# A change to a kernel

A Trainium2 kernel in Tile. Each change is traced through the code before it is run; then its result is given, and at the end why.

## The inputs

From the reference program:

~~~python
D_MODEL = 1024
BATCH = 1
SEQ = 512
DEPTH = 2
MEM_LEN = 256
GRID_W = 64
CHUNK = 128
Q_BLOCK = 128
EPS = 1e-6
GM_GROUPS = 4
GM_GROUP_DIM = 128
GM_WIDTH = GM_GROUPS * GM_GROUP_DIM
HEAD_DIM = 64
N_Q_HEADS = 8
N_KV_HEADS = 2
Q_PER_KV = N_Q_HEADS // N_KV_HEADS
ATT_WIDTH = N_Q_HEADS * HEAD_DIM
KV_WIDTH = N_KV_HEADS * HEAD_DIM
ROPE_THETA = 10000.0
MIX_WIDTH = GM_WIDTH + ATT_WIDTH
IN_WIDTH = 2 * GM_WIDTH + ATT_WIDTH + 2 * KV_WIDTH
SPLITS = (GM_WIDTH, 2 * GM_WIDTH, 2 * GM_WIDTH + ATT_WIDTH, 2 * GM_WIDTH + ATT_WIDTH + KV_WIDTH)
X_HEADS = 4
X_HEAD_DIM = D_MODEL // X_HEADS
N_EXPERTS = 16
EC_FACTOR = 2
EXPERT_FF = 1024
kernel_name = 'hybrid_gmlp_gqa_ec_encoder'
_drawn_inputs = setup_inputs
def setup_inputs(seed: int = 0) -> dict:
    key = jax.random.key(seed)
    ks = jax.random.split(key, 24)
    def nrm(k, shape, scale):
        return jax.random.normal(k, shape, jnp.float32) * scale
    def gain(k, shape):
        return 1.0 + 0.05 * jax.random.normal(k, shape, jnp.float32)
    L, D = DEPTH, D_MODEL
    return {
        'x': nrm(ks[0], (BATCH, SEQ, D), 1.0),
        'mem': nrm(ks[1], (BATCH, MEM_LEN, D), 1.0),
        'mix_norm_g': gain(ks[2], (L, D)),
        'w_in': nrm(ks[3], (L, D, IN_WIDTH), D ** -0.5),
        'gm_v_norm_g': gain(ks[4], (L, GM_WIDTH)),
        'gm_w_s': nrm(ks[5], (L, GM_GROUPS, CHUNK, CHUNK), CHUNK ** -0.5),
        'gm_b_s': gain(ks[6], (L, GM_GROUPS, CHUNK)),
        'q_norm_g': gain(ks[7], (L, HEAD_DIM)),
        'k_norm_g': gain(ks[8], (L, HEAD_DIM)),
        'branch_norm_g': gain(ks[9], (L, 2, GM_WIDTH)),
        'w_out': nrm(ks[10], (L, MIX_WIDTH, D), MIX_WIDTH ** -0.5),
        'xattn_norm_g': gain(ks[11], (L, D)),
        'mem_norm_g': gain(ks[12], (D,)),
        'xattn_w_q': nrm(ks[13], (L, D, D), D ** -0.5),
        'xattn_w_kv': nrm(ks[14], (L, D, 2 * D), D ** -0.5),
        'xattn_w_o': nrm(ks[15], (L, D, D), D ** -0.5),
        'ffn_norm_g': gain(ks[16], (L, D)),
        'w_router': nrm(ks[17], (L, D, N_EXPERTS), D ** -0.5),
        'w_gate': nrm(ks[18], (L, N_EXPERTS, D, EXPERT_FF), D ** -0.5),
        'w_up': nrm(ks[19], (L, N_EXPERTS, D, EXPERT_FF), D ** -0.5),
        'w_down': nrm(ks[20], (L, N_EXPERTS, EXPERT_FF, D), EXPERT_FF ** -0.5),
        'final_norm_g': gain(ks[21], (D,)),
    }
def setup_inputs(seed=0):
    import zlib
    import numpy as np
    out = dict(_drawn_inputs(seed))
    spreads = {}
    factors = {'xattn_norm_g': 5.971, 'mem_norm_g': 5.861, 'ffn_norm_g': 2.703}
    for name, (base, spread) in spreads.items():
        noise = np.random.default_rng([zlib.crc32(name.encode()), seed]).standard_normal(out[name].shape)
        drawn = base * np.exp(spread * noise) if base else spread * noise
        out[name] = jnp.asarray(drawn.astype(out[name].dtype))
    for name, factor in factors.items():
        out[name] = (out[name] * factor).astype(out[name].dtype)
    return out
~~~

## The kernel

This version passes the check below. Parts that the changes do not touch are left out, as marked.

~~~python
import functools
import itertools
import math
from contextlib import ExitStack
import numpy as np
import concourse.bass as bass
import concourse.mybir as mybir
F32 = mybir.dt.float32
F32R = mybir.dt.float32r
I32 = mybir.dt.int32
BF16 = mybir.dt.bfloat16
AF = mybir.ActivationFunctionType
ALU = mybir.AluOpType
AX = mybir.AxisListType
PSUM = bass.MemoryType.PSUM
P = 128
D = 1024
S = 512
L = 2
M = 256
TT = S // P
KD = D // P
NE = 16
CAP = 64
FF = 1024
NH = 8
EPS = 1e-6
class Pieces:
    def __init__(self, t):
        self.t, self.i = t, 0
    def tile(self, shape, dt, name, tag):
        i, n = self.i, shape[1]
        self.i = (i + n) % self.t.shape[1]
        return self.t[:, i:i + n]
def build(tc, a, out):
# ... lines 36 to 38 left out
    def pool(stack, name, bufs=1, **kw):
        return stack.enter_context(tc.tile_pool(name=name, bufs=bufs, reuse_waits="tile", **kw))
    base = pool(es, "base")
    wk = pool(es, "wk", 2)
    RD, RM = 4, 15
    kvp = pool(es, "kvp", 2, side="right")
    KV_FROM = 3
    ring, spare, loads = [None], [False], [0]
    ps = ent(tc.tile_pool(name="ps", bufs=4, space=PSUM))
    def bank(tag):
        return ps.tile([P, 512], F32, name=tag, tag=tag, bufs=4 if tag == "acc" else 2)
    turn = [0]
    def bank2():
        turn[0] ^= 1
        return bank("ms"[turn[0]])
    def slot(shape, dt, nm):
        loads[0] += 1
        if spare[0] and loads[0] % 8 == 0:
            return kvp.tile(shape, dt, name=nm, tag="k")
        return ring[0].tile(shape, dt, name=nm, tag="w")
    def load(src, b, c):
        t = slot([P, b, c], F32, "w")
        nc.sync.dma_start(t, src)
        return t
    def split_ps(p, hi, lo, col=None):
        if col is None:
            first = nc.scalar.activation(hi, p, AF.Copy)
            nc.vector.tensor_tensor(lo, p, hi.bitcast(F32), op=ALU.subtract)
        else:
            first = nc.scalar.activation(hi, p, AF.Copy, scale=col)
            nc.vector.scalar_tensor_tensor(lo, p, col, hi.bitcast(F32), op0=ALU.mult, op1=ALU.subtract)
        return first
    def mm3(o, lh, ll, rh, rl, start, stop):
        nc.tensor.matmul(o, lh, rh, start=start, stop=False)
        nc.tensor.matmul(o, lh, rl, start=False, stop=False)
        nc.tensor.matmul(o, ll, rh, start=False, stop=stop)
    def sumsq(dst, src, n):
        j = wk.tile([P, 512], BF16, name="junk", bufs=1)
        return nc.scalar.activation(j[:, 0:n], src, AF.Square, accum_out=dst)
    def rstd_from(dst, ssq, n, more=None):
        sh = list(ssq.shape)
        w = max(math.prod(sh[1:]), TT)
        if len(sh) == 2:
            v, t = (wk.tile([P, w], F32, name=nm, tag=f"{nm}{w}")[:, 0:sh[1]] for nm in ("nv", "nt"))
        else:
            v, t = (wk.tile(sh, F32, name=nm, tag=f"{nm}{w}") for nm in ("nv", "nt"))
        vec = nc.vector
        if more is None:
            vec.tensor_scalar(v, ssq, n * EPS, None, op0=ALU.add)
        else:
            vec.scalar_tensor_tensor(v, ssq, n * EPS, more, op0=ALU.add, op1=ALU.add)
        y = dst.bitcast(I32)
        vec.tensor_scalar(y, v.bitcast(I32), 1, None, op0=ALU.arith_shift_right)
        vec.tensor_scalar(y, y, -1, 0x5F3759DF, op0=ALU.mult, op1=ALU.add)
        vec.tensor_tensor(t, dst, dst, op=ALU.mult)
        vec.tensor_tensor(t, t, v, op=ALU.mult)
        vec.scalar_tensor_tensor(t, t, -10 / 3, t, op0=ALU.add, op1=ALU.mult)
        vec.scalar_tensor_tensor(dst, t, 5.0, dst, op0=ALU.add, op1=ALU.mult)
        c = 3 / 8 * n ** 0.5
        vec.scalar_tensor_tensor(t, dst, -9 / 128 * c, dst, op0=ALU.mult, op1=ALU.mult)
        vec.tensor_tensor(t, t, v, op=ALU.mult)
        return vec.scalar_tensor_tensor(dst, t, 1.5 * c, dst, op0=ALU.add, op1=ALU.mult)
    pe = [None]
    def warm(n, after):
        p = bank("acc")
        for _ in range(n):
            nosync(nc.tensor.matmul(p[:, 0:P], ident, ident, start=True, stop=True), after, "fills a wait")
    def x_stats():
        return (wk.tile([P, 2, TT], F32, name="ssq_x", tag="ssq_x"), wk.tile([P, TT], F32, name="r_x", tag="r_x"))
    def half_sumsq(ssq, t, half, src=None):
        return sumsq(ssq[:, half, t:t + 1], (x if src is None else src)[:, t, half * 512:(half + 1) * 512], 512)
    def tsl(t):
        return slice(t * P, (t + 1) * P)
    def nosync(after, before, why):
        tc.add_manual_dep(after.ins, before.ins.name,
                          mybir.DependencyInfo(mybir.DependencyClass.NoSync, mybir.DependencyReason.DATA), reason=why)
    WARM = (12, (2, 1, 1, 1, 1, 1, 1, 1), 4, 3)
    x = base.tile([P, TT, D], F32, name="x")
    xin = a["x"].rearrange("(t p) d -> p t d", p=P)
    nc.sync.dma_start(x[:, 0], xin[:, 0])
    ident = base.tile([P, P], F32, name="ident")
    nc.scalar.dma_start(ident, a["cst"][:, 0:P])
    cols = base.tile([P, 80], F32, name="cols")
    nc.scalar.dma_start(cols, a["cols"])
    rkc = base.tile([P, P + 1], F32, name="rkc")
    earlier, slots = rkc[:, 0:P], rkc[:, P:]
    wrt = base.tile([P, KD, L * NE], F32, name="wrt")
    sel = base.tile([P, L, NE], F32, name="sel")
    ones = base.tile([P, 1], F32, name="ones")
    nc.vector.memset(ones, 1.0)
    ones_b = base.tile([P, 64], BF16, name="ones_b")
    nc.vector.memset(ones_b, 1.0)
    C_MIX, C_XAT, C_FFN, C_BR, C_MEM, C_BS = 0, 16, 32, 48, 64, 72
    def col(base_, l, k):
        return cols[:, base_ + l * 8 + k:base_ + l * 8 + k + 1]
    def x_transposed(hs, t, halves=(0, 1), tag=None):
        for half in halves:
            p = bank(tag) if tag else bank2()
            for kk in range(4):
                k = half * 4 + kk
                nc.tensor.transpose(p[:, tsl(kk)], x[:, t, tsl(k)], ident)
            p3 = p.rearrange("p (k s) -> p k s", k=4)
            last = split_ps(p3, hs[half][0][:, :, tsl(t)], hs[half][1][:, :, tsl(t)])
        return last
    def aT_tiles(aTp):
        return [(aTp.tile([P, 4, S], F32R, name="ah", tag="aT"), aTp.tile([P, 4, S], F32R, name="al", tag="aT"))
                for _ in range(2)]
    def stream(wp, src, c0, width, gain=None):
        kp = 2048 // width
        n = 512 // width
        v = src.rearrange("(k p) c -> p k c", p=P)
        nk = v.shape[1]
        for k0 in range(0, nk, kp):
            wt = load(v[:, k0:k0 + kp, c0:c0 + width], kp, width)
            yield from split_w(wp, wt, k0, gain)
    def split_sb(src, hi, lo, eng):
        nc.scalar.activation(hi, src, AF.Copy)
        eng.tensor_tensor(lo, src, hi.bitcast(F32), op=ALU.subtract)
    def split_w(wp, wt, k0, gain=None, eng=None):
        kp, width = wt.shape[1], wt.shape[2]
        n = 512 // width
        for s0 in range(0, kp, n):
            hi = wp.tile([P, n, width], F32R, name="wh", tag="wh")
            lo = wp.tile([P, n, width], F32R, name="wl", tag="wl")
# ... lines 163 to 168 left out
            yield [(k0 + s0 + i, hi[:, i], lo[:, i]) for i in range(n)]
    def tok_group(wp, tag, aT, src, c0, width, evac, gain=None, post=None, mids=(), by=None, parts=None):
        mids = list(mids)
        banks = [bank(tag) if tag else bank2() for _ in range(TT)]
        nk = src.shape[0] // P
        def mm(part, t):
            for k, wh, wl in part:
                h, lo = aT[k // 4]
                mm3(banks[t][:, 0:width], h[:, k % 4, tsl(t)], lo[:, k % 4, tsl(t)], wh, wl, k == 0, k == nk - 1)
        held = []
# ... lines 179 to 197 left out
        for t in range(TT):
            evac(t, banks[t][:, 0:width])
    mem_src = a["mem"].rearrange("(t p) d -> p t d", p=P)
    def kv_tiles():
        spare[0] = False
        return kvp.tile([P, KD, M], F32, name="KT", tag="k"), kvp.tile([P, 2, D], F32, name="V", tag="k")
    rm = base.tile([P, 2], F32, name="rm")
    def mem_transposed(mem, mTh, mTl, first):
        if first:
            ssm = wk.tile([P, 2, 2], F32, name="ssm")
            for t in range(2):
                for half in range(2):
                    half_sumsq(ssm, t, half, mem)
            rstd_from(rm, ssm[:, 0], D, ssm[:, 1])
        for t in range(2):
            nc.vector.tensor_scalar(mem[:, t], mem[:, t], rm[:, t:t + 1], None, op0=ALU.mult)
        for k2 in range(KD // 2):
            p = bank2()
            for i in range(2):
                for t in range(2):
                    nc.tensor.transpose(p[:, tsl(i * 2 + t)], mem[:, t, tsl(2 * k2 + i)], ident)
            for i in range(2):
                k = 2 * k2 + i
                split_ps(p[:, i * M:(i + 1) * M], mTh[:, k], mTl[:, k], col(C_MEM, 0, k))
    def kv_stream(wp, l, q):
        return stream(wp, a["xattn_w_kv"][l], q * 512, 512)
    def k_group(wp, n, mTs, KT, parts):
        ac = [bank("acc") for _ in range(4)]
        for part in parts:
            for k, wh, wl in part:
                for c in range(4):
                    mm3(ac[c][:, 0:M], wh[:, tsl(c)], wl[:, tsl(c)], mTs[0][:, k], mTs[1][:, k], k == 0, k == KD - 1)
        for c in range(4):
            nc.scalar.copy(KT[:, n * 4 + c], ac[c][:, 0:M])
    def v_group(wp, n, mTs, V, parts):
        ac = [bank("acc") for _ in range(2)]
        for part in parts:
            for k, wh, wl in part:
                for c in range(2):
                    mm3(ac[c], mTs[0][:, k, tsl(c)], mTs[1][:, k, tsl(c)], wh, wl, k == 0, k == KD - 1)
        for c in range(2):
            nc.scalar.copy(V[:, c, n * 512:(n + 1) * 512], ac[c])
    class Final:
        def __init__(self):
            (a01, self.r), (b01, _) = x_stats(), x_stats()
            self.ssq = [a01[:, 0], a01[:, 1], b01[:, 0], b01[:, 1]]
            o = [slot([P, 2, D], F32, "o") for _ in range(2)]
            self.o = [o[t // 2][:, t % 2] for t in range(TT)]
        def load_gain(self):
            self.fg = slot([P, D], F32, "fg")
            nc.sync.dma_start(self.fg, a["fg"])
        def added(self, c0, cw, t):
            i = (0, 512, 768).index(c0)
            sumsq(self.ssq[i][:, t:t + 1], x[:, t, c0:c0 + cw], cw)
            if i == 2 and t in (0, TT - 1):
                self.scale(0 if t == 0 else 1, t + 1)
# ... lines 254 to 268 left out
    for l in range(L):
# ... lines 270 to 277 left out
        at = pool(s1, f"at{l}")
# ... lines 279 to 293 left out
        rows = at.tile([P, 768], F32, name="rows")
        nc.sync.dma_start(rows, a["rows"][:, l])
        wsT = at.tile([P, 4, P], F32, name="wsT")
        nc.sync.dma_start(wsT, a["wsT"][:, l * 4:(l + 1) * 4])
        rp = at.tile([P, 2, 2, TT, 64], F32, name="rp")
# ... lines 299 to 307 left out
        qd = at.tile([P, TT, 8, 64], F32, name="qd", tag="qd")
        kd = at.tile([P, TT, 2, 64], F32, name="kd")
        vv = at.tile([P, TT, P], F32, name="vv")
        sq = wk.tile([P, TT, 10], F32, name="sq")
        def qk_in(src, dst, nh, i, t, ssq):
            r = rx[:, t:t + 1]
            s3 = src.rearrange("p (h d) -> p h d", h=nh)
            raw = at.tile([P, 8, 64], F32, name="raw", tag="rj", bufs=3)[:, 0:nh]
            nc.scalar.activation(raw, s3, AF.Copy, scale=r)
            j = at.tile([P, 8, 64], F32, name="rj", tag="rj", bufs=3)[:, 0:nh]
# ... lines 318 to 321 left out
            t1 = at.tile([P, 8, 64], F32, name="rt", tag="rj", bufs=3)[:, 0:nh]
# ... lines 323 to 329 left out
        def kv_evac(t, b):
            qk_in(b[:, 0:P], kd[:, t], 2, 1, t, sq[:, t, 8:10])
            nc.scalar.activation(vv[:, t], b[:, P:M], AF.Copy, scale=rx[:, t:t + 1])
        banks = [bank2() for _ in range(TT)]
        parts = [[], []]
        def kv_mm(half, t):
            if t == 0:
                for part in split_w(wp, kv_w[half], half * 4, gmix):
                    parts[half] += part
            for k, wh, wl in parts[half]:
                h, lo = hT[half]
                mm3(banks[t][:, 0:256], h[:, k % 4, tsl(t)], lo[:, k % 4, tsl(t)], wh, wl, k == 0, k == KD - 1)
# ... lines 342 to 347 left out
        for half, t in seq:
            nosync(half_sumsq(ssq, t, half), last, "after the transposed tokens")
        rstd_from(rx, ssq[:, 0], D, ssq[:, 1])
        for t in range(TT):
            kv_evac(t, banks[t][:, 0:256])
        def pair_transposed(src, h):
            p = bank("m")
            for t in range(TT):
                nc.tensor.transpose(p[:, tsl(t)], src[:, t, h:h + 2].rearrange("p h d -> p (h d)"), ident)
            return p
        HALF = (slice(0, 64), slice(64, P))
        ks = []
        def k_scaled():
            rk = wk.tile([P, TT, 2], F32, name="rk")
            rstd_from(rk, sq[:, :, 8:10], 64)
            nc.vector.tensor_tensor(kd, kd, rk[:, :, :, None].broadcast_to([P, TT, 2, 64]), op=ALU.mult)
        kp = []
        def k_stack(i):
            if i == 0:
                kp.append(pair_transposed(kd, 0))
            p, own, other = kp[0], HALF[i], HALF[1 - i]
            kh = at.tile([P, S], F32R, name="kh", bufs=2)
            kl = at.tile([P, S], F32R, name="kl", bufs=2)
            split_ps(p[own], kh[own], kl[own])
            nc.scalar.activation(kh[other], p[own], AF.Copy)
            nc.vector.tensor_tensor(kl[other], p[own], kh[own].bitcast(F32), op=ALU.subtract)
            ks.append((kh, kl))
        def rest():
            pass
# ... lines 377 to 379 left out
        qsc = wk.tile([P, TT, 8], F32, name="qsc")
        rstd_from(qsc, sq[:, :, 0:8], 64)
        nqsc = wk.tile([P, TT, 8], F32, name="nqsc")
        nc.vector.tensor_scalar(nqsc, qsc, -0.125, None, op0=ALU.mult)
        nc.vector.tensor_scalar(qsc, qsc, 0.125, None, op0=ALU.mult)
        ath = atp.tile([P, 4, S], F32R, name="ath", tag="a2")
        atl = atp.tile([P, 4, S], F32R, name="atl", tag="a2")
        sqs = at.tile([P, S], F32, name="sqs")
        last_exp = [None]
        def q_stack(h):
            p = pair_transposed(qd, h)
            both = []
            for i in range(2):
                own, other = HALF[i], HALF[1 - i]
                qs = at.tile([P, S], F32R, name="qs", bufs=3)
                nc.scalar.activation(qs[own], p[own], AF.Copy)
                nc.vector.tensor_tensor(qs[other], p[own], qs[own].bitcast(F32), op=ALU.subtract)
                both.append(qs)
            return both
        def probs(h, qs, t):
# ... lines 400 to 403 left out
            m = wk.tile([P, 1], F32, name="m", bufs=4)
            nc.vector.tensor_reduce(m, s, axis=AX.X, op=ALU.max)
            nb = wk.tile([P, 1], F32, name="nb", bufs=4)
            nc.vector.tensor_tensor(nb, m, nqsc[:, t, h:h + 1], op=ALU.mult)
            pt = at.tile([P, S], F32, name="P", bufs=7)
            rs = wk.tile([P, 1], F32, name="rs", bufs=4)
            last_exp[0] = nc.scalar.activation(pt, s, AF.Exp, bias=nb, scale=qsc[:, t, h:h + 1], accum_out=rs)
            ri = wk.tile([P, 1], F32, name="ri", bufs=4)
# ... lines 412 to 414 left out
        def p_transposed(Ps, kt):
            p = bank("m")
            for t in range(TT):
                nc.tensor.transpose(p[:, tsl(t)], Ps[t][:, tsl(kt)], ident)
            o = at.tile([P, S], F32, name="PT", bufs=5)
            nc.scalar.copy(o, p)
            return o
        def pv_step(pv, hp, kt, pair):
            kvh = hp // 2
            for i in range(2):
                nc.tensor.matmul(pv[i * 64:(i + 1) * 64], vv[:, kt, kvh * 64:(kvh + 1) * 64], pair[i],
                                 start=kt == 0, stop=kt == TT - 1)
        def pv_out(pv, hp):
            if hp == 0:
                nc.scalar.activation(sqs, pv, AF.Square)
            else:
                sqt = at.tile([P, S], F32, name="sqt", tag="rj", bufs=3)
                nc.scalar.activation(sqt, pv, AF.Square)
                nc.gpsimd.tensor_tensor(sqs, sqs, sqt, op=ALU.add)
            split_ps(pv, ath[:, hp], atl[:, hp], col(C_BR, l, 4 + hp))
# ... lines 435 to 453 left out
        v = at.tile([P, TT, S], F32, name="v")
        u = at.tile([P, TT, S], F32, name="u", tag="qd")
        ssv = wk.tile([P, TT], F32, name="ssv")
        tok_group(wp, "acc", hT, w_in, 512, 512,
                  lambda t, b: nc.vector.tensor_scalar(v[:, t], b, rx[:, t:t + 1], None, op0=ALU.mult), gmix)
        def gelu(dst, src, **kw):
            g = nc.scalar.activation(dst, src, AF.Gelu_apprx_tanh, **kw)
            nosync(g, last_exp, "one table switch")
# ... lines 462 to 465 left out
        rv = wk.tile([P, TT], F32, name="rv")
# ... lines 467 to 470 left out
        r_at = wk.tile([P, TT], F32, name="r_at")
# ... lines 472 to 475 left out
        def out_proj(tag, pair, r0, n, r, **kw):
            def evac(t, b):
                xs_ = x[:, t, n * 512:(n + 1) * 512]
                nc.vector.scalar_tensor_tensor(xs_, b, r[:, t:t + 1], xs_, op0=ALU.mult, op1=ALU.add)
            tok_group(wp, tag, [pair], a["w_out"][l][r0:r0 + 512], n * 512, 512, evac, **kw)
        ssg = wk.tile([P, TT], F32, name="ssg")
        r_gm = wk.tile([P, TT], F32, name="r_gm")
        gmh = aTp.tile([P, 4, S], F32R, name="gmh", tag="aT")
        gml = aTp.tile([P, 4, S], F32R, name="gml", tag="aT")
# ... lines 485 to 496 left out
        for t in range(TT):
            sumsq(ssg[:, t:t + 1], u[:, t], 512)
        rstd_from(r_gm, ssg, 512)
        s1.close()
        out_proj("acc", (ath, atl), 512, 0, r_at)
        out_proj("acc", (ath, atl), 512, 1, r_at)
        if l == 0:
            mTs = [atp.tile([P, KD, M], F32R, name="mT", tag="a2") for _ in range(2)]
            mem_transposed(load(mem_src, 2, D), *mTs, first=True)
            KT, V = kv_tiles()
        out_proj("acc", (gmh, gml), 0, 0, r_gm)
        s3 = ExitStack()
        xb = pool(s3, f"xb{l}")
        hT = [(aTp.tile([P, 4, S], F32R, name="ah", tag="aT"), aTp.tile([P, 4, S], F32R, name="al", tag="aT")),
              (xb.tile([P, 4, S], F32R, name="ah1", tag="ah1"), xb.tile([P, 4, S], F32R, name="al1", tag="al1"))]
        ssq, rx = x_stats()
        def x1_done(half):
            def f(t):
                x_transposed(hT, t, (half,))
                half_sumsq(ssq, t, half)
            return f
# ... lines 518 to 520 left out
        xsc = wk.tile([P, TT], F32, name="xsc")
        nc.vector.tensor_scalar(xsc, rx, 1.0 / 16.0, None, op0=ALU.mult)
        nxsc = wk.tile([P, TT], F32, name="nxsc")
# ... lines 524 to 527 left out
        qh = xb.tile([P, KD, S], F32R, name="qh")
        ql = xb.tile([P, KD, S], F32R, name="ql")
        def q_group(n):
            ac = [bank("acc") for _ in range(4)]
            for part in stream(wp, a["xattn_w_q"][l], n * 512, 512, (C_XAT, l)):
                for k, wh, wl in part:
                    h, lo = hT[k // 4]
                    for c in range(4):
                        mm3(ac[c], wh[:, tsl(c)], wl[:, tsl(c)], h[:, k % 4], lo[:, k % 4], k == 0, k == KD - 1)
            for c in range(4):
                split_ps(ac[c], qh[:, n * 4 + c], ql[:, n * 4 + c])
        def scores(hp):
            Ps, kk = [], []
            for i in range(2):
                h = 2 * hp + i
                hi = xb.tile([P, 2, M], F32R, name="kh", bufs=2)
                lo = xb.tile([P, 2, M], F32R, name="kl", bufs=2)
                split_ps(KT[:, 2 * h:2 * h + 2], hi, lo)
                kk.append((hi, lo))
            for t in range(TT):
# ... lines 548 to 553 left out
                m = wk.tile([P, 2], F32, name="m2", bufs=4)
                nc.vector.tensor_reduce(m, s.rearrange("p (i m) -> p i m", i=2), axis=AX.X, op=ALU.max)
                nb = wk.tile([P, 2], F32, name="nb2", bufs=4)
                nc.vector.tensor_scalar(nb, m, nxsc[:, t:t + 1], None, op0=ALU.mult)
                pt = xb.tile([P, 2, M], F32, name="P", bufs=8)
                rs = wk.tile([P, 2], F32, name="rs2", bufs=4)
# ... lines 560 to 562 left out
                ri = wk.tile([P, 2], F32, name="ri2", bufs=4)
# ... lines 564 to 576 left out
        for hp, Ps in ((0, P0), (1, P1)):
            oh = aTp.tile([P, 4, S], F32R, name="oh", tag="aT")
            ol = aTp.tile([P, 4, S], F32R, name="ol", tag="aT")
            for i in range(2):
                h = 2 * hp + i
                Vh = xb.tile([P, 2, M], F32R, name="Vh", tag="kh", bufs=2)
                Vl = xb.tile([P, 2, M], F32R, name="Vl", tag="kl", bufs=2)
                split_ps(V[:, :, h * M:(h + 1) * M], Vh, Vl)
                PT = []
                pp = xb.tile([P, 4, S], F32R, name="PT4", tag=("ah1", "al1")[i])
# ... lines 587 to 604 left out
        def o_evac(n):
            def f(t, b):
                w = 256 if n and t == TT - 1 else 512
                for c in range(0, 512, w):
                    xs_ = x[:, t, n * 512 + c:n * 512 + c + w]
                    nc.vector.tensor_tensor(xs_, b[:, c:c + w], xs_, op=ALU.add)
            return f
# ... lines 612 to 615 left out
        lgA = wk.tile([P, TT, NE], F32, name="lgA", bufs=1)
        xt2 = pool(dense, f"x2t{l}", 2)
        x2t = {}
        def x2_transposed(t, half):
            x2t[t, half] = xt2.tile([P, 4, P], F32, name="x2t")
            nq = 2 if half and t == TT - 1 else 1
            w = 4 // nq
            for q in range(nq):
# ... lines 624 to 627 left out
                if nq == 2:
                    dst = wk.tile([P, 1], F32, name="m", bufs=4) if q == 0 else ssq[:, 1, t:t + 1]
                    j = wk.tile([P, 512], BF16, name="junk", bufs=1)[:, 0:w * P]
# ... lines 631 to 639 left out
        def x2_logits(t, half):
            for kk in range(4):
                pe[0] = nc.tensor.matmul(plg[kk * 32:(kk + 1) * 32, tsl(t)], wrt[:, half * 4 + kk], x2t[t, half][:, kk],
                                         start=True, stop=True)
            if half == 1:
                lgp[t] = (xt2.tile([P, P], F32, name="lgp", bufs=1) if t < TT - 1 else
                          xt2.tile([P, 4, P], F32, name="lg3", tag="x2t")[:, 0])
                nc.scalar.copy(lgp[t], plg[:, tsl(t)])
            elif t == TT - 1:
                lgp[0] = xt2.tile([P, 4, P], F32, name="lg0", tag="x2t")
                nc.scalar.copy(lgp[0], plg.rearrange("p (t s) -> p t s", t=TT))
        def x2_summed(t, half):
            pe[0] = nc.tensor.matmul(pl[:, half, t], lgp[t] if half else lgp[0][:, t], sel[:, l], start=True, stop=True)
        def half0_summed():
            for t in range(TT):
                x2_summed(t, 0)
            nc.scalar.copy(lgA, pl[:, 0])
        def x2_done(t):
            x2_transposed(t, 1)
            if t > 1:
                x2_summed(t - 2, 1)
            if t > 0:
                x2_logits(t - 1, 1)
# ... lines 663 to 671 left out
        ext = pool(mo, f"ext{l}", 2)
        mp = pool(mo, f"mo{l}")
        lg = mp.tile([P, TT, NE], F32, name="lg", tag="hs0")
        sm = wk.tile([P, TT], F32, name="sm")
        aff = mp.tile([P, TT, NE // 2, 3], F32, name="aff")
        def bc(v):
            return v[:, :, None].broadcast_to([P, TT, NE])
# ... lines 679 to 690 left out
        def rank_rows(pr):
            ab = [mp.tile([P, S], F32, name="ab", tag=f"hs{e}") for e in range(2)]
            n = 2 if pr == 0 else 1
            for e in range(2):
                for h in range(n):
                    p, w = bank2(), TT // n
                    for t in range(h * w, (h + 1) * w):
                        pe[0] = nc.tensor.transpose(p[:, tsl(t - h * w)],
                                                    aff[:, t, pr, 1 + e:2 + e].broadcast_to([P, P]), ident)
                    (nc.vector.tensor_copy if h and e == 0 else nc.scalar.copy)(
                        ab[e][:, h * w * P:(h + 1) * w * P], p[:, 0:w * P])
            return ab
        last_oS, last_xg = [None], [None]
        def rank_compare(pr, e, ab):
            res = []
            for j in range(TT):
                c = mp.tile([P, S + P], BF16, name="cmp", bufs=4)
# ... lines 708 to 712 left out
                if pr == 0 and e == 0 and j < 3:
                    if j == 0:
                        tie = mp.tile([P, 3, P], BF16, name="tie", tag="xkl", bufs=2)
# ... lines 716 to 725 left out
        def rank_count(pr, e, cs, fill=()):
# ... lines 727 to 735 left out
            if e == 1:
                oSs[pr] = mp.tile([P, S], F32R, name="oS", bufs=2)
                p = cnt.pop(pr)
                for h in range(2 if pr == 0 else 1):
                    hs_ = slice(h * M, S if pr else (h + 1) * M)
                    last_oS[0] = nc.vector.tensor_scalar(oSs[pr][:, hs_], p[:, hs_], slots, None, op0=ALU.is_equal)
        wg_, wu_, wd_ = a["w_gate"][l], a["w_up"][l], a["w_down"][l]
        def wload(src, e, k0, c0, cw=512, kw=4):
            if not xs and c0 > 0 and k0 == 4 and e % 2 and src is not wd_:
                t = ext.tile([P, 4, 512], F32, name="w", tag="x")
                nc.sync.dma_start(t, src[e].rearrange("(k p) c -> p k c", p=P)[:, k0:k0 + 4, c0:c0 + cw])
                return t
            return load(src[e].rearrange("(k p) c -> p k c", p=P)[:, k0:k0 + kw, c0:c0 + cw], kw, cw)
        rsl = mp.tile([P, 8], F32, name="rsl")
        gx = mp.tile([P, 8], F32, name="gx")
        def slot_scalars(pr, oG):
            p = bank2()
            for t in range(TT):
                nc.tensor.matmul(p[:, 0:3], oG[:, t].bitcast(F32), aff[:, t, pr], start=t == 0, stop=t == TT - 1)
            nc.vector.tensor_copy(rsl[:, pr:pr + 1], p[:, 0:1])
            for e in range(2):
                sl = slice(e * 64, (e + 1) * 64)
                nc.vector.tensor_copy(gx[sl, pr:pr + 1], p[sl, 1 + e:2 + e])
        def gather(pr, src):
            split = {}
            def split_tokens(c):
                f = slice(c * M, (c + 1) * M)
                split[c] = []
                early = pr == 0 and c == 1
                for i in range(2):
                    kw = [dict(tag=f"hT{i}"), dict(tag=f"hs{i}")] if early else [dict(bufs=2)] * 2
                    xkh = mp.tile([P, 2, M], F32R, name="xkh", **kw[0])
                    xkl = mp.tile([P, 2, M], F32R, name="xkl", **kw[1])
                    hi = nc.scalar.activation(xkh, src[i][:, :, f], AF.Copy)
                    eng = nc.vector if early else nc.gpsimd
                    lo = eng.tensor_tensor(xkl, src[i][:, :, f], xkh.bitcast(F32), op=ALU.subtract)
                    if early:
                        nosync(lo, last_oS[0], "not waited for yet")
                    elif pr == 0 and c == 2:
                        nosync(hi, last_xg[0], "not waited for yet")
                    split[c].append((xkh, xkl))
            if pr == 0:
                split_tokens(0)
                split_tokens(1)
            oG = mp.tile([P, TT, P], F32R, name="oG")
            n = 2 if pr == 0 else 1
            for h in range(n):
                p, w = bank2(), TT // n
                for t in range(w):
                    pe[0] = nc.tensor.transpose(p[:, tsl(t)], oSs[pr][:, tsl(h * w + t)].bitcast(F32), ident)
                nc.scalar.copy(oG[:, h * w:(h + 1) * w], p[:, 0:w * P].rearrange("p (t s) -> p t s", t=w))
            if pr == 0:
                warm(WARM[3], pe[0])
            xT = mp.tile([P, KD, P], F32, name="xT")
            def gathered(c, between=None):
                if c not in split:
                    split_tokens(c)
                p = bank2()
                for t in range(TT):
                    xkh, xkl = split[c][t // 2]
                    nc.tensor.matmul(p[:, 0:M], oG[:, t], xkh[:, t % 2], start=t == 0, stop=False)
                    nc.tensor.matmul(p[:, 0:M], oG[:, t], xkl[:, t % 2], start=False, stop=t == TT - 1)
                    if between is not None and t == 2:
                        between()
                xg = mp.tile([P, M], F32, name="xg", **(dict(tag="cmp", bufs=4) if pr == 0 and c == 1 else {}))
                last_xg[0] = nc.scalar.copy(xg, p[:, 0:M])
                return xg
            def turned(c, xg):
                p = bank2()
                for i in range(2):
                    nc.tensor.transpose(p[:, tsl(i)], xg[:, tsl(i)], ident)
                g2 = cols[:, C_FFN + l * 8 + 2 * c:C_FFN + l * 8 + 2 * c + 2]
                nc.vector.tensor_tensor(xT[:, 2 * c:2 * c + 2], p[:, 0:M].rearrange("p (i s) -> p i s", i=2),
                                        g2[:, :, None].broadcast_to([P, 2, P]), op=ALU.mult)
            def step(c, more=None):
                xg = gathered(c)
                if more is None:
                    return turned(c, xg)
                turned(more, gathered(more, lambda: turned(c, xg)))
            return oG, xT, step
        warm(WARM[0], pe[0])
        ab = rank_rows(0)
        for e in range(2):
            cs = rank_compare(0, e, ab)
            rank_count(0, e, cs, WARM[1])
        warm(WARM[2], pe[0])
        oG, xT, step = gather(0, (x[:, 0:2], x[:, 2:4]))
        xs = []
        for pr in range(NE // 2):
            ee = (2 * pr, 2 * pr + 1)
            rs1 = rsl[:, pr:pr + 1]
            q = pr + 1
            todo = [[] for _ in range(9)]
            rr, cc, gg = [], {}, []
            def later(i, f, *args):
                todo[i].append(functools.partial(f, *args))
            if q < NE // 2:
                later(0, lambda: rr.extend(rank_rows(q)))
                for e in range(2):
                    later(e, lambda e: cc.update({e: rank_compare(q, e, rr)}), e)
                    later(e + 1, lambda e: rank_count(q, e, cc[e]), e)
                later(3, lambda: gg.extend(gather(q, xs)))
                for c in range(4):
                    later(4 + c, lambda c: gg[2](c), c)
                later(7, lambda: slot_scalars(q, gg[0]))
            def between(i):
                for f in todo[i]:
                    f()
            hTs = [None, None]
            def hidden(n, ga, ua):
                hs = mp.tile([P, 512], F32, name="hs", tag=f"hs{n}")
                nc.scalar.activation(hs, ga, AF.Silu, scale=rs1)
                nc.vector.scalar_tensor_tensor(hs, ua, rs1, hs, op0=ALU.mult, op1=ALU.mult)
                return hs
            def hidden_transposed(n, hs):
                p = bank2()
                for j in range(4):
                    nc.tensor.transpose(p[:, tsl(j)], hs[:, tsl(j)], ident)
                hTs[n] = mp.tile([P, 4, P], F32, name=f"hT{n}")
                nc.vector.tensor_copy(hTs[n], p.rearrange("p (j s) -> p j s", j=4))
            def scatter(c0, cw, y):
                yh = mp.tile([P, 512], F32R, name="yh", tag="xkh", bufs=2)[:, 0:cw]
                yl = mp.tile([P, 512], F32R, name="yl", tag="xkl", bufs=2)[:, 0:cw]
                split_ps(y, yh, yl, gx[:, pr:pr + 1])
                def add():
                    for t in range(TT):
                        o = bank2()[:, 0:cw]
                        nc.tensor.matmul(o, oSs[pr][:, tsl(t)], yh, start=True, stop=False)
                        nc.tensor.matmul(o, oSs[pr][:, tsl(t)], yl, start=False, stop=True)
                        xs_ = x[:, t, c0:c0 + cw]
                        nc.vector.tensor_tensor(xs_, o, xs_, op=ALU.add)
                        if final is not None:
                            final.added(c0, cw, t)
                return add
            hss = []
            for n in range(2):
                acc = [bank("acc") for _ in range(2)]
                for k0 in (0, 4):
                    ws = {(gi, e): wload(src, ee[e], k0, n * 512) for e in range(2) for gi, src in enumerate((wg_, wu_))}
                    if pr == 0 and n == 0:
                        step(0, 1) if k0 == 0 else step(2)
                    for gi in range(2):
                        for k in range(k0, k0 + 4):
                            if pr == 0 and n == 0 and gi == 0 and k == 5:
                                step(3)
                            for e in range(2):
                                nc.tensor.matmul(acc[gi][e * 64:(e + 1) * 64], xT[:, k, e * 64:(e + 1) * 64],
                                                 ws[gi, e][:, k - k0], start=k == 0, stop=k == KD - 1)
                    if n == 1 and k0 == 0:
                        hidden_transposed(0, hss[0])
                    between(2 * n + k0 // 4)
                    if pr == 0 and n == 0 and k0 == 4:
                        slot_scalars(0, oG)
                    if pr == 0 and n == 1 and k0 == 4:
                        for i in range(2):
                            xs.append(ext.tile([P, 2, D], F32, name="xs", tag="x"))
# ... lines 892 to 895 left out
            for n, (c0, cw) in enumerate(parts):
                y = bank("acc")[:, 0:cw]
                for k0, kw in ((0, 4), (4, 4)) if n < 2 else ((0, 4), (4, 2), (6, 2)):
                    wd = [wload(wd_, ee[e], k0, c0, cw, kw) for e in range(2)]
                    for k in range(k0, k0 + kw):
                        for e in range(2):
                            nc.tensor.matmul(y[e * 64:(e + 1) * 64], hTs[k // 4][:, k % 4, e * 64:(e + 1) * 64],
                                             wd[e][:, k - k0], start=k == 0, stop=k == KD - 1)
                    if n == 0 and k0 == 0:
                        hidden_transposed(1, hss[1])
                    if n < 2:
                        between(4 + 2 * n + k0 // 4)
                    if n > 0 and k0 == 0:
                        add()
                if final is not None and n + 1 == len(parts):
                    final.load_gain()
                add = scatter(c0, cw, y)
            add()
            between(8)
            if gg:
                oG, xT, step = gg
            if l + 1 < L and KV_FROM <= pr < KV_FROM + 4:
                n = pr - KV_FROM
                if n == 0:
                    mTs = [slot([P, KD, M], F32R, "mT") for _ in range(2)]
                    kvw = Pieces(slot([P, 4, 512], F32R, "wkv"))
                    KT, V = kv_tiles()
                    mem_transposed(load(mem_src, 2, D), *mTs, first=False)
                (k_group if n < 2 else v_group)(kvw, n % 2, mTs, KT if n < 2 else V, kv_stream(kvw, l + 1, n))
# ... lines 925 to 927 left out
    es.close()
_BIG = ("w_in", "w_out", "xattn_w_q", "xattn_w_kv", "xattn_w_o", "w_gate", "w_up", "w_down")
def host_arrays(inp):
    f = np.float32
    g = {k: np.asarray(v) for k, v in inp.items()}
    arr = {k: np.ascontiguousarray(g[k]) for k in _BIG}
    arr["x"] = np.ascontiguousarray(g["x"].reshape(S, D))
    arr["mem"] = np.ascontiguousarray(g["mem"].reshape(M, D))
    def cols(v):
        return v.reshape(-1, P).T
    arr["cols"] = np.ascontiguousarray(np.concatenate(
        [cols(g["mix_norm_g"]), cols(g["xattn_norm_g"]), cols(g["ffn_norm_g"]), cols(g["branch_norm_g"]),
         cols(g["mem_norm_g"]), cols(g["gm_b_s"])], axis=1))
    qk = []
    for l in range(L):
        for v in (g["q_norm_g"][l], g["k_norm_g"][l]):
            qk += [v, v.reshape(32, 2)[:, ::-1].reshape(64)]
    row = np.stack([np.concatenate([g["gm_v_norm_g"][l]] + qk[4 * l:4 * l + 4]) for l in range(L)])
    arr["rows"] = np.ascontiguousarray(np.broadcast_to(row, (P,) + row.shape))
    arr["fg"] = np.ascontiguousarray(np.broadcast_to(g["final_norm_g"], (P, D)))
    arr["wsT"] = np.ascontiguousarray(g["gm_w_s"].transpose(3, 0, 1, 2).reshape(P, L * 4, P))
    arr["wrt"] = np.ascontiguousarray(g["w_router"].reshape(L, KD, P, NE).transpose(2, 1, 0, 3).reshape(P, KD, L * NE))
    arr["sel"] = np.ascontiguousarray(np.tile(np.eye(32, dtype=f), (4, 1)).reshape(P, L, NE))
    t = np.arange(S)
    fr = np.exp((-math.log(10000.0) * np.arange(16, dtype=f) / f(16)).astype(f)).astype(f)
    ang = np.concatenate([(t // 64).astype(f)[:, None] * fr, (t % 64).astype(f)[:, None] * fr], axis=1)
    c, s = np.cos(ang).astype(f), np.sin(ang).astype(f)
    c2 = np.repeat(c, 2, axis=1)
    s2 = np.stack([-s, s], axis=-1).reshape(S, 64)
    rope = np.stack([c2, s2]).reshape(2, TT, P, 64).transpose(2, 0, 1, 3)
    arr["rope"] = np.ascontiguousarray(rope.astype(f))
    arr["cst"] = np.concatenate([np.eye(P, dtype=f), np.triu(np.ones((P, P), f), 1),
                                 (np.arange(P, dtype=f) % CAP)[:, None]], axis=1)
    return arr
def kernel(**inputs):
# ... lines 963 to 967 left out
    a = {k: nc.dram_tensor("i_" + k, v.shape, mybir.dt.from_np(v.dtype), kind="ExternalInput").ap()
         for k, v in arr.items()}
    out = nc.dram_tensor("o_x", (S, D), F32, kind="ExternalOutput").ap()
# ... lines 971 to 975 left out
~~~

## The check

Each version is built for the chip and then run in the instruction-level simulator with its race detector on. The run must end, and the outputs must be finite and agree with the reference within bounds. A version can fail by a data race, a semaphore race, a deadlock, NaN or inf, wrong values, a read of memory that it has not written, or a refusal by the build. The simulator fills memory that was never written with NaN and refuses most reads of bytes that still belong to an earlier tile. Tile gives a tile its slot at its first write; tiles of one tag take their slots in the order in which the code first writes them, while other ready work may be reordered; a deadlock over slots is found when the kernel is built. The race detector takes semaphore waits and drains, with what follows from them, as order. Queue order serves between TensorE's matmuls and transposes, except in the row-tile case below; on another engine it does not order a compute instruction's write after an earlier compute instruction's read, whatever the distance. It also counts as data races, when nothing orders them, two engines on one PSUM bank and 32-partition quadrant, reads included; two matmuls from different row tiles of one tiling mode into one bank and quadrant; and two Pool instructions in which different Q7 cores both read or both write the same 16 partitions, the cores being counted from each operand's start partition. A wait on an engine's compute instruction covers its earlier compute instructions. Most reads of SBUF or PSUM bytes last written under another tensor's name are refused, padding included.

## Change 1, to the kernel above

~~~diff
--- before.py
+++ after.py
@@ -25,13 +25,6 @@
 FF = 1024
 NH = 8
 EPS = 1e-6
-class Pieces:
-    def __init__(self, t):
-        self.t, self.i = t, 0
-    def tile(self, shape, dt, name, tag):
-        i, n = self.i, shape[1]
-        self.i = (i + n) % self.t.shape[1]
-        return self.t[:, i:i + n]
 def build(tc, a, out):
     nc = tc.nc
     es = ExitStack()
@@ -42,7 +35,7 @@
     wk = pool(es, "wk", 2)
     RD, RM = 4, 15
     kvp = pool(es, "kvp", 2, side="right")
-    KV_FROM = 3
+    KV_FROM = 2
     ring, spare, loads = [None], [False], [0]
     ps = ent(tc.tile_pool(name="ps", bufs=4, space=PSUM))
     def bank(tag):
@@ -112,7 +105,7 @@
     def nosync(after, before, why):
         tc.add_manual_dep(after.ins, before.ins.name,
                           mybir.DependencyInfo(mybir.DependencyClass.NoSync, mybir.DependencyReason.DATA), reason=why)
-    WARM = (12, (2, 1, 1, 1, 1, 1, 1, 1), 4, 3)
+    WARM = (10, (2, 1, 1, 1, 1, 1, 1, 1), 2, 1)
     x = base.tile([P, TT, D], F32, name="x")
     xin = a["x"].rearrange("(t p) d -> p t d", p=P)
     nc.sync.dma_start(x[:, 0], xin[:, 0])
@@ -202,23 +195,23 @@
         spare[0] = False
         return kvp.tile([P, KD, M], F32, name="KT", tag="k"), kvp.tile([P, 2, D], F32, name="V", tag="k")
     rm = base.tile([P, 2], F32, name="rm")
-    def mem_transposed(mem, mTh, mTl, first):
-        if first:
-            ssm = wk.tile([P, 2, 2], F32, name="ssm")
+    def mem_stats(mem):
+        ssm = wk.tile([P, 2, 2], F32, name="ssm")
+        for t in range(2):
+            for half in range(2):
+                half_sumsq(ssm, t, half, mem)
+        rstd_from(rm, ssm[:, 0], D, ssm[:, 1])
+    def mem_scaled(mem, eng):
+        for t in range(2):
+            eng.tensor_scalar(mem[:, t], mem[:, t], rm[:, t:t + 1], None, op0=ALU.mult)
+    def mem_turned(mem, mTs, k2):
+        p = bank2()
+        for i in range(2):
             for t in range(2):
-                for half in range(2):
-                    half_sumsq(ssm, t, half, mem)
-            rstd_from(rm, ssm[:, 0], D, ssm[:, 1])
-        for t in range(2):
-            nc.vector.tensor_scalar(mem[:, t], mem[:, t], rm[:, t:t + 1], None, op0=ALU.mult)
-        for k2 in range(KD // 2):
-            p = bank2()
-            for i in range(2):
-                for t in range(2):
-                    nc.tensor.transpose(p[:, tsl(i * 2 + t)], mem[:, t, tsl(2 * k2 + i)], ident)
-            for i in range(2):
-                k = 2 * k2 + i
-                split_ps(p[:, i * M:(i + 1) * M], mTh[:, k], mTl[:, k], col(C_MEM, 0, k))
+                nc.tensor.transpose(p[:, tsl(i * 2 + t)], mem[:, t, tsl(2 * k2 + i)], ident)
+        for i in range(2):
+            k = 2 * k2 + i
+            split_ps(p[:, i * M:(i + 1) * M], mTs[0][:, k], mTs[1][:, k], col(C_MEM, 0, k))
     def kv_stream(wp, l, q):
         return stream(wp, a["xattn_w_kv"][l], q * 512, 512)
     def k_group(wp, n, mTs, KT, parts):
@@ -502,7 +495,11 @@
         out_proj("acc", (ath, atl), 512, 1, r_at)
         if l == 0:
             mTs = [atp.tile([P, KD, M], F32R, name="mT", tag="a2") for _ in range(2)]
-            mem_transposed(load(mem_src, 2, D), *mTs, first=True)
+            mem = load(mem_src, 2, D)
+            mem_stats(mem)
+            mem_scaled(mem, nc.vector)
+            for k2 in range(KD // 2):
+                mem_turned(mem, mTs, k2)
             KT, V = kv_tiles()
         out_proj("acc", (gmh, gml), 0, 0, r_gm)
         s3 = ExitStack()
@@ -741,11 +738,15 @@
                     last_oS[0] = nc.vector.tensor_scalar(oSs[pr][:, hs_], p[:, hs_], slots, None, op0=ALU.is_equal)
         wg_, wu_, wd_ = a["w_gate"][l], a["w_up"][l], a["w_down"][l]
         def wload(src, e, k0, c0, cw=512, kw=4):
-            if not xs and c0 > 0 and k0 == 4 and e % 2 and src is not wd_:
-                t = ext.tile([P, 4, 512], F32, name="w", tag="x")
-                nc.sync.dma_start(t, src[e].rearrange("(k p) c -> p k c", p=P)[:, k0:k0 + 4, c0:c0 + cw])
-                return t
             return load(src[e].rearrange("(k p) c -> p k c", p=P)[:, k0:k0 + kw, c0:c0 + cw], kw, cw)
+        def first_load(src, k0, c0):
+            if not xs and c0 > 0 and k0 == 6:
+                t = ext.tile([P, 2, 2, 512], F32, name="w", tag="x")
+            else:
+                t = slot([P, 2, 2, 512], F32, "w")
+            for e in range(2):
+                nc.sync.dma_start(t[:, e], src[e].rearrange("(k p) c -> p k c", p=P)[:, k0:k0 + 2, c0:c0 + 512])
+            return t
         rsl = mp.tile([P, 8], F32, name="rsl")
         gx = mp.tile([P, 8], F32, name="gx")
         def slot_scalars(pr, oG):
@@ -821,6 +822,45 @@
         warm(WARM[2], pe[0])
         oG, xT, step = gather(0, (x[:, 0:2], x[:, 2:4]))
         xs = []
+        plan = {}
+        def planned(step, f, *args):
+            plan.setdefault(divmod(step, 8), []).append(functools.partial(f, *args))
+        if l + 1 < L:
+            kv = {}
+            def kv_start():
+                kv["out"] = kv_tiles()
+                kv["mT"] = [slot([P, KD, M], F32R, "mT") for _ in range(2)]
+                kv["hi"], kv["lo"] = (slot([P, KD, M], F32R, "wkv") for _ in range(2))
+                kv["mem"] = load(mem_src, 2, D)
+            def kv_load(u):
+                v = a["xattn_w_kv"][l + 1].rearrange("(k p) c -> p k c", p=P)
+                kv["w"] = load(v[:, :, u * M:(u + 1) * M], KD, M)
+            def kv_split(k0):
+                for k in range(k0, k0 + 4, 2):
+                    split_ps(kv["w"][:, k:k + 2], kv["hi"][:, k:k + 2], kv["lo"][:, k:k + 2])
+            def kv_products(u):
+                mh, ml = kv["mT"]
+                ac = [bank("acc") for _ in range(2)]
+                for k in range(KD):
+                    wh, wl = kv["hi"][:, k], kv["lo"][:, k]
+                    for c in range(2):
+                        if u < 4:
+                            mm3(ac[c][:, 0:M], wh[:, tsl(c)], wl[:, tsl(c)], mh[:, k], ml[:, k], k == 0, k == KD - 1)
+                        else:
+                            mm3(ac[c][:, 0:M], mh[:, k, tsl(c)], ml[:, k, tsl(c)], wh, wl, k == 0, k == KD - 1)
+                for c in range(2):
+                    dst = kv["out"][0][:, 2 * u + c] if u < 4 else kv["out"][1][:, c, (u - 4) * M:(u - 3) * M]
+                    nc.scalar.copy(dst, ac[c][:, 0:M])
+            step0 = 8 * KV_FROM
+            planned(step0, kv_start)
+            planned(step0 + 1, lambda: mem_scaled(kv["mem"], nc.gpsimd))
+            for k2 in range(KD // 2):
+                planned(step0 + 2 + k2, lambda k2: mem_turned(kv["mem"], kv["mT"], k2), k2)
+            for u in range(8):
+                planned(step0 + 4 + 4 * u, kv_load, u)
+                planned(step0 + 5 + 4 * u, kv_split, 0)
+                planned(step0 + 6 + 4 * u, kv_split, 4)
+                planned(step0 + 7 + 4 * u, kv_products, u)
         for pr in range(NE // 2):
             ee = (2 * pr, 2 * pr + 1)
             rs1 = rsl[:, pr:pr + 1]
@@ -838,9 +878,11 @@
                 for c in range(4):
                     later(4 + c, lambda c: gg[2](c), c)
                 later(7, lambda: slot_scalars(q, gg[0]))
+            mm = [None]
             def between(i):
-                for f in todo[i]:
-                    f()
+                with tc.issue_after(mm[0].ins):
+                    for f in todo[i] + plan.get((pr, i), []):
+                        f()
             hTs = [None, None]
             def hidden(n, ga, ua):
                 hs = mp.tile([P, 512], F32, name="hs", tag=f"hs{n}")
@@ -871,16 +913,23 @@
             for n in range(2):
                 acc = [bank("acc") for _ in range(2)]
                 for k0 in (0, 4):
-                    ws = {(gi, e): wload(src, ee[e], k0, n * 512) for e in range(2) for gi, src in enumerate((wg_, wu_))}
-                    if pr == 0 and n == 0:
-                        step(0, 1) if k0 == 0 else step(2)
-                    for gi in range(2):
-                        for k in range(k0, k0 + 4):
-                            if pr == 0 and n == 0 and gi == 0 and k == 5:
-                                step(3)
+                    if pr == 0:
+                        parts = [(gi, (k1, k1 + 1), first_load(src, k1, n * 512))
+                                 for k1 in (k0, k0 + 2) for gi, src in enumerate((wg_, wu_))]
+                    else:
+                        pairs = [[wload(src, e, k0, n * 512) for src in (wg_, wu_)] for e in ee]
+                        parts = [(gi, range(k0, k0 + 4), [pairs[e][gi] for e in range(2)]) for gi in range(2)]
+                    for i, (gi, ks, ws) in enumerate(parts):
+                        if pr == 0 and n == 0 and i % 2 == 0:
+                            if k0 + i == 0:
+                                step(0, 1)
+                            elif k0 > 0:
+                                step(k0 // 2 + i // 2)
+                        for k in ks:
                             for e in range(2):
-                                nc.tensor.matmul(acc[gi][e * 64:(e + 1) * 64], xT[:, k, e * 64:(e + 1) * 64],
-                                                 ws[gi, e][:, k - k0], start=k == 0, stop=k == KD - 1)
+                                w = ws[:, e, k - ks[0]] if pr == 0 else ws[e][:, k - ks[0]]
+                                mm[0] = nc.tensor.matmul(acc[gi][e * 64:(e + 1) * 64], xT[:, k, e * 64:(e + 1) * 64], w,
+                                                         start=k == 0, stop=k == KD - 1)
                     if n == 1 and k0 == 0:
                         hidden_transposed(0, hss[0])
                     between(2 * n + k0 // 4)
@@ -899,7 +948,7 @@
                     wd = [wload(wd_, ee[e], k0, c0, cw, kw) for e in range(2)]
                     for k in range(k0, k0 + kw):
                         for e in range(2):
-                            nc.tensor.matmul(y[e * 64:(e + 1) * 64], hTs[k // 4][:, k % 4, e * 64:(e + 1) * 64],
+                            mm[0] = nc.tensor.matmul(y[e * 64:(e + 1) * 64], hTs[k // 4][:, k % 4, e * 64:(e + 1) * 64],
                                              wd[e][:, k - k0], start=k == 0, stop=k == KD - 1)
                     if n == 0 and k0 == 0:
                         hidden_transposed(1, hss[1])
@@ -914,17 +963,11 @@
             between(8)
             if gg:
                 oG, xT, step = gg
-            if l + 1 < L and KV_FROM <= pr < KV_FROM + 4:
-                n = pr - KV_FROM
-                if n == 0:
-                    mTs = [slot([P, KD, M], F32R, "mT") for _ in range(2)]
-                    kvw = Pieces(slot([P, 4, 512], F32R, "wkv"))
-                    KT, V = kv_tiles()
-                    mem_transposed(load(mem_src, 2, D), *mTs, first=False)
-                (k_group if n < 2 else v_group)(kvw, n % 2, mTs, KT if n < 2 else V, kv_stream(kvw, l + 1, n))
             oSs.pop(pr)
         mo.close()
         rst.close()
+        if l + 1 < L:
+            KT, V = kv["out"]
     es.close()
 _BIG = ("w_in", "w_out", "xattn_w_q", "xattn_w_kv", "xattn_w_o", "w_gate", "w_up", "w_down")
 def host_arrays(inp):
~~~

### Trace

1. Hunks in order.
- `Pieces` is removed, together with its only printed use.
- `KV_FROM` goes from 3 to 2, and the `WARM` counts shrink.
- `mem_transposed` splits into `mem_stats`, `mem_scaled` and `mem_turned`. The layer 0 call makes the same instructions.
- `wload` loses its `ext` branch. New `first_load` makes a [P,2,2,512] tile, tag "x" or from `slot`.
- New `plan`, `planned`, `kv_start`, `kv_load`, `kv_split`, `kv_products`, using tags "k", "w", "acc", "m", "s".
- `between` runs inside `tc.issue_after(mm[0].ins)` and also runs plan entries.
- The gate/up loop is rebuilt around `parts`. `mm[0]` is recorded there and in the down loop.
- The old KV block goes, and `KT, V = kv["out"]` follows the pools' close.

2. Names. `planned(step, ...)` has its own parameter, and `step0` is new, so the gather's `step` survives. `ks` overwrites the attention list, which each layer recreates. `parts` is overwritten by the gate/up loop, and then `for n, (c0, cw) in enumerate(parts)` reads it. Lines 892 to 895 are left out. The old MoE loop printed no `parts` assignment, and an assignment ahead of the gate/up loop would have to be printed, since the loop body is printed in full up to there. That leaves the hidden lines as the place where the list of pairs is set, after the overwrite. `mm[0]` is set by the k0=0 matmuls before `between(0)`.

3. What does `first_load` fetch? It is called as `first_load(src, k1, n * 512)` with `src` = `wg_` or `wu_`, and reads `src[e]` for e=0,1. It runs only for pr 0, where `ee` = (0,1), so the experts match. For k0=0, parts are (g,k 0-1), (u,0-1), (g,2-3), (u,2-3). `ws[:, e, k - ks[0]]` is [P,512]. Each `acc[gi]` half sees k in 0..7 in order, starting at k=0. The tile is 8 KiB per partition, the same as the ring tiles. The `ext` branch fires at n=1, k1=6, for two tiles against bufs 2, as before. Both are read by the k=6,7 matmuls before `xs` takes the slots.

4. Is `xT` written before it is read? At n=0, k0=0, i=0, `step(0, 1)` writes xT[:,0:4]. At i=2, `k0 + i` is 2 and `k0 > 0` is false, so nothing runs, and k=2,3 already exist. At k0=4, i=0, `step(2)` writes k=4,5. At i=2, `step(2+1)` writes k=6,7 ahead of part (g,6-7). Every read is covered. For pr>0, `pairs[e][gi]` is expert `ee[e]`, matrix gi, which is the old mapping.

5. Plan timing, with step0=16.
- `kv_start` is at (2,0), `mem_scaled` at (2,1), and `mem_turned` at (2,2) to (2,5).
- u=0: load (2,4), splits (2,5) and (2,6), products (2,7). mT is complete at (2,5).
- u=1: steps 24 to 27, which are (3,0) to (3,3).
- u=7: steps 48 to 51, which are (6,0) to (6,3).
- The `divmod` index is never 8, and `between(0..7)` runs for every pr, with `4 + 2n + k0//4` covering 4 to 7. All entries run.

6. Values of KV. `kv_load(u)` takes columns 256u to 256u+256 for all k. For u<4, `ac[c]` = wh[:, tsl(c)]ᵀ·m holds K features 256u+128c, so it belongs to chunk 2u+c, matching the old `n * 4 + c` over 512 columns. For u≥4, `ac[c]` = mTᵀ·w goes to V[:, c, (u-4)·256:...], from column 1024+(u-4)·256. In `mm3`, lh·rh + lh·rl + ll·rh holds in both argument orders. `mem` is reloaded and scaled once by `rm`, written in layer 0. The numbers equal the old ones.

7. Operand legality. `split_ps` on an SBUF source already appears as `split_ps(KT[...], hi, lo)`. Both vector inputs start at partition 0, so the quadrant hang rule does not apply. The F32R operands have N=256 and M=128. `mem_scaled` on GpSimd uses SBUF only, with a pointer scalar, and all operands start at partition 0. Each Q7 core therefore touches its own 16 partitions, and the cross-core race count has nothing to match. Its two instructions write disjoint `mem[:, t]`. Whether the builder accepts this `tensor_scalar` form on GpSimd, the Trainium skill does not say.

8. Overwriting `hi` and `lo`. `kv_split(0)` for u+1 writes hi[:,0:4] after the products of u read it. These are tracked tile accesses with a TensorE reader and ScalarE/VectorE writers, so Tile emits the wait. The scalar write of `hi` followed by the vector read is an ordinary dependency, and every k is written before the first product.

9. Can "acc" (bufs 4) run out?
- Even u, at `between(7)`: y of n=1 is live and its readers come later in `scatter`. y of n=0 was read by `split_ps` in its `scatter`. Live count is 1+2=3.
- Odd u, at `between(3)`: the n=1 pair is live and `hidden(1)` reads it later. With `ac` that makes 4. This fits only if the n=0 pair is released.
- `hidden_transposed(0, hss[0])` ran at n=1, k0=0, so `hidden(0)` has already read that pair, and four slots suffice exactly.
- The next y then waits on `hidden(1)` or the copies. On TensorE nothing those need comes after y.

10. "m"/"s" banks. `mem_turned` takes one `bank2()` and drains it in the same call. The longer-lived `cnt` bank is allocated in hidden lines, and is popped at `rank_count(q, 1)` in `between(2)`, whose `todo` entries run before plan entries. At (2,2) it is already read when `mem_turned` starts, so no extra holder arises.

11. Ring "w". The ring's construction is left out; `RM = 4, 15` suggests 15 slots in this phase. Long holders are mT×2, hi and lo, which makes 4 against the old 3. `mem` is held until (2,5), and `kv["w"]` from load to second split. At (2,4) it is 4+mem+w = 6, plus two down tiles; the worst moment is in pr 3, when `mem` is released: 4+w = 5, plus a gate/up group of 4 needed together, 9 in all. Slots come from a free pool at first write, and `xs` lives in `ext`. No deadlock follows from these counts.

12. Tag "k". `kv_tiles()` clears `spare[0]` first, so no later `slot` goes to `kvp` in this layer. Earlier spare weights there are read by pr≤2 matmuls, before KT's first write at (2,7) and V's at step 35, (4,3). Layer 0's KT and V were finished in cross-attention.

13. Can `issue_after` close a cycle? Edges run from TensorE instructions traced later to `mm[0]`, traced earlier, so they point along program order. `mm[0]` reads only tiles written before it. The queue position of `todo` work changes, but its data dependencies remain Tile's. The removed block carried no manual edge.

14. Weighing. No index, value or coverage fault turned up. The riskiest new access is the `kv_products` pair at `between(3)`, with all four "acc" slots held, closed by `hidden_transposed(0, hss[0])` preceding it. Residual risks rank as a slot deadlock in the ring or PSUM through unseen lines, then a build refusal of the GpSimd scaling. The forecast is a pass.

Verdict before the run: it passes the check (chance of passing: 72 in 100).

### Result

The version passed the check.

## Why change 1 passed

A near version deadlocked:

~~~text
DeadlockException: Deadlock detected!
Tile V_5206 (needed by I-6623, InstTensorCopy from kernel.py::855) is waiting for a slot of tag 'k' of pool 'kvp' (bufs=2); all of that tag's slots are held by KT_5205, mT_5202.
Tile acc_6891 (needed by I-6896, InstMatmult from kernel.py::951) is waiting for a slot of tag 'acc' (without tag= or offset=, a tile's tag is its name) of pool 'ps' (bufs=4); all of that tag's slots are held by acc_6573, acc_6574, acc_6836, acc_6837.
[cut]
~~~

From that version to this one (the hunks that bear on the fault; 4 others are left out):

~~~diff
--- before.py
+++ after.py
@@ -829,21 +829,19 @@
             kv = {}
             def kv_start():
+                kv["out"] = kv_tiles()
                 kv["mT"] = [slot([P, KD, M], F32R, "mT") for _ in range(2)]
-                kv["hi"] = slot([P, KD, M], F32R, "wkv")
-                kv["out"] = kv_tiles()
+                kv["hi"], kv["lo"] = (slot([P, KD, M], F32R, "wkv") for _ in range(2))
                 kv["mem"] = load(mem_src, 2, D)
             def kv_load(u):
-                kv["w"] = slot([P, KD, M], F32R, "wkv")
                 v = a["xattn_w_kv"][l + 1].rearrange("(k p) c -> p k c", p=P)
-                nc.sync.dma_start(kv["w"].bitcast(F32), v[:, :, u * M:(u + 1) * M])
+                kv["w"] = load(v[:, :, u * M:(u + 1) * M], KD, M)
             def kv_split(k0):
                 for k in range(k0, k0 + 4, 2):
-                    w, hi = kv["w"][:, k:k + 2], kv["hi"][:, k:k + 2]
-                    split_ps(w.bitcast(F32), hi, w)
+                    split_ps(kv["w"][:, k:k + 2], kv["hi"][:, k:k + 2], kv["lo"][:, k:k + 2])
             def kv_products(u):
                 mh, ml = kv["mT"]
                 ac = [bank("acc") for _ in range(2)]
                 for k in range(KD):
-                    wh, wl = kv["hi"][:, k], kv["w"][:, k]
+                    wh, wl = kv["hi"][:, k], kv["lo"][:, k]
                     for c in range(2):
                         if u < 4:
~~~

The tightest place is tag "k" of `kvp`, which has two slots. Both must go to `KT` and `V`, which live into the next layer. `slot` sends every eighth tile there while `spare[0]` is set, and `kv_tiles` opens with `spare[0] = False`. In this version `kv["out"] = kv_tiles()` is the first line of `kv_start`, so `mT`, `hi`, `lo` and `mem` all come from the ring.

The near version called `slot([P, KD, M], F32R, "mT")` before `kv_tiles()`. The message shows the effect: `V_5206` waits for a "k" slot, and the two are held by `KT_5205` and `mT_5202`. For u≥4, `kv_products` reads `mT` and copies into `V`. `mT` is released only after u=7, whose matmuls need "acc" slots that the blocked copies at u=4 and later never free. The wait of `acc_6891` likely follows from this; the message is cut.

The rule comes from the code and the message: a tile waits while all slots of its tag are held. The old block also took both `mT` tiles and `kvw` before `kv_tiles()`, but there with another count in `loads`, so likely none of the three calls fell on an eighth. The reorder alone is not run.

The trace in hindsight. Step 12 decided it: "`kv_tiles()` clears `spare[0]` first, so no later `slot` goes to `kvp`". That is the line the near version had out of order. One number in step 12 is false: `V` is first written by `kv_products` at u=4, step 16+7+16 = 39, which is (4,7), not step 35, (4,3); the argument holds with the later step. Step 11 overcounts at (2,4): `hi` and `lo` get their slots only at their first write, in `kv_split` at (2,5). Step 2 (`parts` reassigned), step 10 (`cnt`) and step 11 (15 ring slots) rested on left-out lines, and step 9 inferred the place of `hidden(0)`. The pass settles that the ring and the four "acc" slots suffice, that `parts` is reset, and that the build accepts `mem_scaled` on GpSimd. Step 14 ranked "acc" as riskiest, while the near version names tag "k" first. On the chip: not run.

To carry over. When an allocator helper diverts some tiles into another tag under a flag, check that long-lived tiles are allocated after the flag is cleared, and count the holders of that tag against its `bufs` at each first write.
